# A change to a kernel

A Trainium2 kernel in raw Bass. Each change is traced through the code before it is run; then its result is given, and at the end why.

## The inputs

From the reference program:

~~~python
D_MODEL = 1024
BATCH = 1
SEQ = 512
DEPTH = 1
D_LRU = 1024
LRU_HEADS = 16
LRU_HEAD_DIM = D_LRU // LRU_HEADS
CONV_WIDTH = 4
LRU_C = 8.0
D_POOL = 512
POOL_WINDOWS = (2, 4, 8, 16)
POOL_GROUPS = len(POOL_WINDOWS)
POOL_GROUP_DIM = D_POOL // POOL_GROUPS
D_IN = 2 * D_LRU + D_POOL + 2 * D_MODEL
N_GROUPS = 4
EXPERTS_PER_GROUP = 8
N_EXPERTS = N_GROUPS * EXPERTS_PER_GROUP
TOP_K_EXPERT = 2
D_EXPERT = 512
EXPERT_BLOCK = 256
PLE_DIM = 256
EPS = 1e-6
kernel_name = "hybrid_rglru_pool_hmoe_ple"
_drawn_inputs = setup_inputs
def setup_inputs(seed: int = 0) -> dict:
    key = jax.random.key(seed)
    ks = jax.random.split(key, 32)
    L, D = DEPTH, D_MODEL
    nrm = lambda k, shape, scale: jax.random.normal(k, shape, jnp.float32) * scale
    a_lo, a_hi = 0.9 ** (1.0 / LRU_C), 0.999 ** (1.0 / LRU_C)
    a0 = jax.random.uniform(ks[9], (L, D_LRU), jnp.float32, a_lo, a_hi)
    return {
        "x": nrm(ks[0], (BATCH, SEQ, D), 1.0),
        "p": nrm(ks[1], (DEPTH, BATCH, SEQ, PLE_DIM), 1.0),
        "norm_mix_g": 1.0 + nrm(ks[2], (L, D), 0.05),
        "w_in": nrm(ks[3], (L, D, D_IN), D ** -0.5),
        "conv_w": nrm(ks[4], (L, CONV_WIDTH, D_LRU), CONV_WIDTH ** -0.5),
        "conv_b": nrm(ks[5], (L, D_LRU), 0.02),
        "w_rg": nrm(ks[6], (L, LRU_HEADS, LRU_HEAD_DIM, LRU_HEAD_DIM), LRU_HEAD_DIM ** -0.5),
        "b_rg": nrm(ks[7], (L, D_LRU), 0.02),
        "w_ig": nrm(ks[8], (L, LRU_HEADS, LRU_HEAD_DIM, LRU_HEAD_DIM), LRU_HEAD_DIM ** -0.5),
        "b_ig": nrm(ks[10], (L, D_LRU), 0.02),
        "lru_lambda": jnp.log(a0) - jnp.log1p(-a0),
        "w_pool": nrm(ks[11], (L, POOL_GROUPS, POOL_GROUP_DIM, POOL_GROUP_DIM), POOL_GROUP_DIM ** -0.5),
        "pool_scale": 1.0 + nrm(ks[12], (L, D_POOL), 0.05),
        "w_up_a": nrm(ks[13], (L, D_LRU, D), D_LRU ** -0.5),
        "w_up_b": nrm(ks[14], (L, D_POOL, D), D_POOL ** -0.5),
        "w_out": nrm(ks[15], (L, D, D), D ** -0.5),
        "norm_ffn_g": 1.0 + nrm(ks[16], (L, D), 0.05),
        "w_router_group": nrm(ks[17], (L, D, N_GROUPS), D ** -0.5),
        "b_router_group": nrm(ks[18], (L, N_GROUPS), 0.01),
        "w_router_expert": nrm(ks[19], (L, D, N_EXPERTS), D ** -0.5),
        "b_router_expert": nrm(ks[20], (L, N_EXPERTS), 0.01),
        "w_gate_e": nrm(ks[21], (L, N_EXPERTS, D, D_EXPERT), D ** -0.5),
        "w_up_e": nrm(ks[22], (L, N_EXPERTS, D, D_EXPERT), D ** -0.5),
        "w_down_e": nrm(ks[23], (L, N_EXPERTS, D_EXPERT, D), D_EXPERT ** -0.5),
        "norm_ple_g": 1.0 + nrm(ks[24], (L, D), 0.05),
        "w_ple": nrm(ks[25], (L, PLE_DIM, D), PLE_DIM ** -0.5),
        "w_ple_gate": nrm(ks[26], (L, D, D), D ** -0.5),
        "final_norm_g": 1.0 + nrm(ks[27], (D,), 0.05),
    }
def setup_inputs(seed=0):
    import zlib
    import numpy as np
    out = dict(_drawn_inputs(seed))
    spreads = {}
    factors = {'b_rg': 23.68,
     'b_ig': 17.827,
     'b_router_group': 3.137,
     'b_router_expert': 3.835,
     'norm_ple_g': 6.846}
    for name, (base, spread) in spreads.items():
        noise = np.random.default_rng([zlib.crc32(name.encode()), seed]).standard_normal(out[name].shape)
        drawn = base * np.exp(spread * noise) if base else spread * noise
        out[name] = __import__('jax').numpy.asarray(drawn.astype(out[name].dtype))
    for name, factor in factors.items():
        out[name] = (out[name] * factor).astype(out[name].dtype)
    return out
~~~

## The kernel

This version passes the check below. Parts that the changes do not touch are left out, as marked.

~~~python
from contextlib import ExitStack
import concourse.bass as bass
from concourse import mybir
ALU = mybir.AluOpType
ACT = mybir.ActivationFunctionType
AX = mybir.AxisListType
F32 = mybir.dt.float32
F32R = mybir.dt.float32r
BF16 = mybir.dt.bfloat16
I32 = mybir.dt.int32
U32 = mybir.dt.uint32
P = 128
# ... lines 13 to 20 left out
C = 64
BIG = 1e30
def build(nc, x, p, norm_mix_g, w_in, conv_w, conv_b, w_rg, b_rg, w_ig, b_ig, lru_lambda, w_pool, pool_scale,
          w_up_a, w_up_b, w_out, norm_ffn_g, w_router_group, b_router_group, w_router_expert, b_router_expert,
          w_gate_e, w_up_e, w_down_e, norm_ple_g, w_ple, w_ple_gate, final_norm_g, out):
    _, S, D = x.shape
    TT = S // P
    KD = D // P
    NX = conv_w.shape[2] // P
    NB = w_up_b.shape[1] // P
    NG = b_router_group.shape[1]
    NE = b_router_expert.shape[1]
    PG = NE // NG
    FE = w_gate_e.shape[3]
    KF = FE // P
    KP = p.shape[3] // P
    NL = NG + NE
    HALF = D // 2
    FAR = 4096
    PAIRS = NE // 2
    TEAM = 4
    TEAMS = NE // TEAM
    assert NE % 4 == 0 and S == 512 and D == 1024
    loads = [(which, e) for which in range(2) for e in range(2)]
    for first in range(2, NE, 2):
        loads += [(which, e) for which in range(2) for e in (first, first + 1)] + [(2, first - 2), (2, first - 1)]
# ... lines 47 to 64 left out
    y_rows = nc.dram_tensor("expert_rows", [2 * S, D], F32, kind="Internal").ap()
    ctx = ExitStack()
    with ctx:
# ... lines 68 to 84 left out
        gain = sb("gain", [P, D])
        junk = sb("junk", [P, D])
        h1 = r1[:, :].rearrange("p (i d) -> p i d", i=TT)
# ... lines 88 to 90 left out
        def h1T(i):
            return (r4[:, 0:D], gain[:, :])[i % 2].rearrange("p (k t) -> p k t", k=KD)
# ... lines 93 to 115 left out
        def high_half(n, h):
            return block_half(slot_r[1 + 2 * (n % 2)][:, :], h)
        def whole_half(n, h):
            return block_half(ring[:, 2 + 2 * (n % 2), :], h)
        def low_half(n, h):
            return block_half(slot_r[2 + 2 * (n % 2)][:, :], h)
        def gate_b(j):
            return ring[:, 7, (4 + j) * S:(5 + j) * S] if j < 4 else merged[:, j, :]
        def gate_a(j):
            return (junk, gain)[j % 4 // 2][:, (j % 2) * S:(j % 2 + 1) * S]
        def yrow(m):
            return (r1[:, 3 * D:4 * D], r4[:, 0:D])[m % 2]
        def xT(k):
            return (gain, junk)[k // 4][:, k % 4 * TEAM * C:(k % 4 + 1) * TEAM * C]
        def rows_high(i):
            return r2_r[:, i * D:(i + 1) * D].rearrange("p (k q) -> p k q", k=KD)
        def rows_low(i):
            return (r4_r[:, D:2 * D] if i == 0 else r1_r[:, (i - 1) * D:i * D]).rearrange("p (k q) -> p k q", k=KD)
        def h1_by_k(i):
            return h1[:, i, :].rearrange("p (q k) -> p k q", k=KD)
# ... lines 136 to 141 stand in the diff
        tap = lambda j, c: prm[:, j * NX + c:j * NX + c + 1]
        col = lambda row, c: prm[:, row * NX + c:row * NX + c + 1]
        lam = prm[:, 7 * NX:8 * NX]
        spt = sb("spt", [P, 6, NX])
        decay = sb("decay", [P, NX])
        ident = sb("ident", [P, P])
        before = sb("before", [P, P], BF16)
        ones = sb("ones", [P, P], BF16)
        iota = sb("iota", [P, C])
        token = sb("token", [P, TT])
        rcount = sb("rcount", [P, PAD])
        eps = sb("eps", [P, 1])
        ssq = sb("ssq", [P, 4 * TT])
        std = sb("std", [P, 4 * TT])
        rstd = sb("rstd", [P, 4 * TT])
        wrt = sb("wrt", [P, KD, NL])
        brt = sb("brt", [P, NL])
        lg = sb("lg", [P, TT, NL])
        gain_col = sb("gain_col", [P, KD])
        g4 = sb("g4", [P, 4, TT, NG])
        t4 = sb("t4", [P, 12, TT])
        def by_expert(at):
            return at.rearrange("p (i e) -> p i e", i=TT)
        el = by_expert(sig[:, 0:TT * NE])
        cand = by_expert(sig[:, TT * NE:2 * TT * NE])
        routed = by_expert(sig[:, 2 * TT * NE:3 * TT * NE])
        oh1 = by_expert(sig[:, 3 * TT * NE:4 * TT * NE])
        oh2 = by_expert(hT[:, 0, :])
# ... lines 170 to 174 left out
        row_i = sb("row_i", [P, PAIRS], U32)
        factor = sb("factor", [P, PAIRS, 2])
        bank = [ctx.enter_context(nc.psum_tensor(f"bank{b}", [P, 512], F32)) for b in range(8)]
# ... lines 178 to 181 left out
        gain_in = sem("gain_in")
# ... lines 183 to 252 left out
        xT_ready = sem("xT_ready")
# ... lines 254 to 256 left out
        row_ready = sem("row_ready")
        gate_psum = sem("gate_psum")
        gate_up_psum = sem("gate_up_psum")
# ... lines 260 to 262 left out
        hT_psum = sem("hT_psum")
        hT_ready = sem("hT_ready")
        y_psum = sem("y_psum")
        y_stored = sem("y_stored")
        rows_taken = sem("rows_taken")
        scattered = [sem(f"scattered{b}") for b in range(2)]
        row_free = sem("row_free")
# ... lines 270 to 276 left out
        h2_ready = sem("h2_ready")
# ... lines 278 to 296 left out
        def split_high(act, n, h):
            act.wait_ge(half_in[n % 2][h], 16 * sum(1 for m, g in halves if m <= n and m % 2 == n % 2 and g == h))
            nc.scalar.activation(high_half(n, h), whole_half(n, h), ACT.Copy).then_inc(high_ready, 1)
# ... lines 300 to 304 left out
        def gate_low(eng, api, step):
            h, ks = gate_steps[step]
            eng.wait_ge(pg_high_ready, step + 1)
            api.tensor_tensor(gate_part("low", h)[:, ks, :], gate_part("whole", h)[:, ks, :], gate_part("high", h)[:, ks, :],
                              ALU.subtract).then_inc(pg_low_ready, 1)
# ... lines 310 to 313 left out
        def lows_at(n, h):
            at = [x for x in halves if low_engine[x] == low_engine[n, h]]
            return low_ready[low_engine[n, h]], at.index((n, h)) + 1
        def wslot(n, k):
            return expert_slots[n % LEAD].rearrange("p (k f) -> p k f", k=k)
        wple = ring[:, 2, 0:KP * D].rearrange("p (k n) -> p k n", k=KP)
        p_rows = ring[:, 2, KP * D:KP * D + TT * KP * P].rearrange("p (i n) -> p i n", i=TT)
        pT = ring[:, 2, KP * D + TT * KP * P:KP * D + 2 * TT * KP * P].rearrange("p (k t) -> p k t", k=KP)
        def y_back(i, k):
            at = (2 * (i % 2) + k) * D
            return ring[:, 7 - 4 * (i // 2), at:at + D]
        ple = ring[:, 4, :].rearrange("p (i d) -> p i d", i=TT)
        u3 = r2[:, :].rearrange("p (i d) -> p i d", i=TT)
        u3T_high = slot_r[1][:, :].rearrange("p (k t) -> p k t", k=KD)
        u3T_low = slot_r[2][:, :].rearrange("p (k t) -> p k t", k=KD)
        psig = r4[:, 0:2 * HALF].rearrange("p (b d) -> p b d", b=2)
        final_gain = r4[:, 2 * HALF:4 * HALF]
# ... lines 331 to 337 left out
        def _(sp):
# ... lines 339 to 342 left out
            def load_expert(n):
                which, e = loads[n]
                if which < 2:
                    src = (w_gate_e, w_up_e)[which][0, e].rearrange("(p k) n -> p (k n)", p=P)
# ... lines 347 to 349 left out
            def load_half(n, h, landed_):
                which, e = loads[n]
                src = (w_gate_e, w_up_e, w_down_e)[which][0, e].rearrange("(p k) n -> p (k n)", p=P)
# ... lines 353 to 372 left out
            for n, h in halves:
# ... lines 374 to 381 left out
                if (n, h) == (FIRST_OUT, 1):
                    for i in range(TT):
                        sp.dma_start(h1[:, i, :], x[0, i * P:(i + 1) * P, :]).then_inc(x_back[i], 16)
# ... lines 385 to 390 left out
            def load_gate(step):
                h, ks = gate_steps[step]
                sp.dma_start(gate_part("whole", h)[:, ks, :], wg[:, ks, h * HALF:(h + 1) * HALF]).then_inc(pg_in[step], 16)
            rounds = sp.value_load(rounds_i[0:1, 0:1], min_val=1, max_val=S // C)
            final = sp.snap(rounds * PAIRS - PAIRS)
            with sp.Fori(0, rounds) as r:
                n0 = sp.snap(r * PAIRS)
                def wait_expert_read(n):
                    which, e = loads[n]
                    sp.wait_ge((gate_psum, gate_up_psum, y_psum)[which], n0 + (e // 2 + 1))
# ... lines 401 to 426 left out
            sp.wait_ge(row_free, rounds * PAIRS + 2)
# ... lines 428 to 432 left out
            for q in range(2 * TT):
                i, part = q // 2, slice((q % 2) * HALF, (q % 2 + 1) * HALF)
# ... lines 435 to 438 left out
        def _(pool):
# ... lines 440 to 456 left out
            nc.gpsimd.iota(iota[:, :], pattern=[[1, C]], base=0, channel_multiplier=0,
# ... lines 458 to 491 left out
            rounds = pool.value_load(rounds_i[0:1, 0:1], min_val=1, max_val=S // C)
            pool.sem_inc(row_free, 2)
            last_row = pool.to_reg(2 * S - 1)
            def release_row(n0, m):
                pool.wait_ge(scattered[m % 2], n0 * 8 + 16 * (m // 2 + 1))
                pool.sem_inc(row_free, 1)
            with pool.Fori(0, rounds) as r:
                n0 = pool.snap(r * PAIRS)
                for m in range(PAIRS):
                    pool.wait_ge(y_stored, n0 * 2 + (2 * m + 4))
                    pool.sem_inc(rows_taken, 1)
                    nc.gpsimd.indirect_dma_start(
                        out=y_rows, out_offset=bass.IndirectOffsetOnAxis(ap=row_i[:, m:m + 1], axis=0),
                        in_=yrow(m), in_offset=None, bounds_check=last_row,
# ... lines 506 to 508 left out
                release_row(n0, PAIRS - 1)
        @block.scalar
        def _(act):
# ... lines 512 to 517 left out
            act.dma_start(gain[:, :], norm_mix_g[0].partition_broadcast(P)).then_inc(gain_in, 16)
            def norm(q, src):
                after(nc.scalar.activation(junk[:, :], src, ACT.Square, accum_out=ssq[:, q:q + 1]))
                nc.scalar.activation(std[:, q:q + 1], ssq[:, q:q + 1], ACT.Sqrt, bias=eps[:, 0:1],
                                     scale=1.0 / D).then_inc(std_done, 1)
            def copy_transposed(q, dst, banks):
                i, h = q // 2, q % 2
                act.wait_ge(ut_psum, q + 1)
                dst_k = dst[:, 4 * h:4 * h + 4, (i % TT) * P:(i % TT + 1) * P]
                nc.scalar.activation(dst_k, bank[banks[q % 4]][:, :].rearrange("p (k t) -> p k t", k=4),
                                     ACT.Copy).then_inc(ut_ready, 1)
            act.wait_ge(const_ready, 1)
            after(nc.scalar.activation(std[:, 0:1], eps[:, :], ACT.Sqrt))
            for i in range(TT):
                act.wait_ge(x_in[i], 16)
                norm(i, xin[:, i, :])
                if i >= 2:
                    copy_transposed(2 * i - 4, uT_high, (4, 5, 6, 7))
                    copy_transposed(2 * i - 3, uT_high, (4, 5, 6, 7))
            split_high(act, 0, 0)
            for q in range(2 * TT - 4, 2 * TT):
                copy_transposed(q, uT_high, (4, 5, 6, 7))
            split_high(act, 0, 1)
            act.wait_ge(decay_arg, 1)
            nc.scalar.activation(spt[:, 1, :], spt[:, 0, :], ACT.Exp, scale=-1.0).then_inc(decay_exp, 1)
            split_high(act, 1, 0)
            def conv_tap(c):
# ... lines 545 to 549 left out
                nc.scalar.activation(xc[:, c % 4, :], bank[t % 4][:, :], ACT.Identity, bias=col(4, c),
                                     scale=tap(3, c)).then_inc(conv_base, 1)
            def lru_gates(c):
# ... lines 553 to 560 left out
                nc.scalar.activation(lru_t[:, b, :], lru_t[:, b, :], ACT.Tanh, scale=decay[:, c:c + 1]).then_inc(tanh_ready, 1)
                act.wait_ge(tanh_ready, c + 1)
                act.wait_ge(sqrt_free, c + 1)
                nc.scalar.activation(lru_t[:, b, :], lru_t[:, b, :], ACT.Sqrt, scale=-4.0).then_inc(sqrt_ready, 1)
            def pool_copy(g):
                t = position["xb", g]
                act.wait_ge(tile_done, t + 1)
                nc.scalar.activation(xbp[:, g, PAD:W], bank[t % 4][:, :], ACT.Copy).then_inc(xb_copied, 1)
            def gelu(c):
# ... lines 570 to 576 left out
                nc.scalar.activation(gel[:, b, :], gel[:, b, :], ACT.Sigmoid, scale=GELU_SCALE).then_inc(gsig_ready, 1)
            def ha_split(c):
# ... lines 579 to 581 left out
                nc.scalar.activation(ha_high(c), ha[:, c, :], ACT.Copy).then_inc(ha_high_ready, 1)
            def pool_scaled(g):
                act.wait_ge(mixed, g + 1)
                nc.scalar.activation(hb_high[:, g, :], bank[4 + g][:, :], ACT.Copy,
                                     scale=prm[:, 8 * NX + g:8 * NX + g + 1]).then_inc(hb_ready, 1)
# ... lines 587 to 597 left out
            def merged_split(j):
                act.wait_ge(merged_sum, j + 1)
                nc.scalar.activation(merged_high[:, j, :], merged[:, j, :], ACT.Copy).then_inc(merged_high_ready, 1)
# ... lines 601 to 622 left out
            def row_norm(i):
                after(nc.scalar.activation(junk[:, :], h1[:, i, :], ACT.Square, accum_out=ssq[:, TT + i:TT + i + 1]))
                nc.scalar.activation(std[:, TT + i:TT + i + 1], ssq[:, TT + i:TT + i + 1], ACT.Sqrt, bias=eps[:, 0:1],
                                     scale=1.0 / D).then_inc(row_std_done, 1)
            def copy_row_half(i, h):
                act.wait_ge(rows_psum, 2 * i + h + 1)
                if i >= 2:
                    act.wait_ge(logits_psum, i - 1)
                nc.scalar.activation(h1T(i)[:, 4 * h:4 * h + 4, :],
                                     bank[4 + (2 * i + h) % 3][:, :].rearrange("p (k t) -> p k t", k=4),
                                     ACT.Copy).then_inc(rows_ready, 1)
            def row_high(i):
                nc.scalar.activation(rows_high(i), h1_by_k(i), ACT.Copy).then_inc(rows_high_ready, 1)
            for i in range(TT - 1):
                act.wait_ge(h1_ready, TT + i + 1)
                row_norm(i)
                copy_row_half(i, 0)
                copy_row_half(i, 1)
                row_high(i)
            copy_row_half(TT - 1, 0)
            act.wait_ge(h1_ready, 2 * TT)
            row_norm(TT - 1)
            row_high(TT - 1)
            act.wait_ge(gdiff_ready, 1)
# ... lines 647 to 655 stand in the diff
                act.wait_ge(gate_psum, n0 + (m + 1))
# ... lines 657 to 673 stand in the diff
                h, ks = gate_steps[step]
                act.wait_ge(pg_in[step], 16)
                nc.scalar.activation(gate_part("high", h)[:, ks, :], gate_part("whole", h)[:, ks, :],
                                     ACT.Copy).then_inc(pg_high_ready, 1)
            def copy_ple(q):
                act.wait_ge(ple_psum, q + 1)
                nc.scalar.activation(ple[:, q // 2, (q % 2) * HALF:(q % 2 + 1) * HALF], ple_bank(q)[:, :],
                                     ACT.Copy).then_inc(ple_ready, 1)
            act.wait_ge(pT_psum, 1)
            nc.scalar.activation(pT[:, 0, :], bank[6][:, :], ACT.Copy).then_inc(pT0_ready, 1)
# ... lines 684 to 702 stand in the diff
                    act.wait_ge(h3_ready, q - 1)
                nc.scalar.activation(psig[:, q % 2, :], bank[q % 4][:, :], ACT.Sigmoid).then_inc(pg_sig, 1)
                i, part = q % TT, slice(q // TT * HALF, (q // TT + 1) * HALF)
                n = 3 * TT + i
                if q < TT:
                    act.wait_ge(h3_ready, q + 1)
                    nc.scalar.activation(junk[:, part], h1[:, i, part], ACT.Square,
                                         accum_out=ssq[:, n:n + 1]).then_inc(half_square, 1)
                else:
                    after(nc.scalar.activation(std[:, n:n + 1], eps[:, :], ACT.Sqrt))
                    act.wait_ge(h3_ready, q + 1)
                    after(nc.scalar.activation(junk[:, part], h1[:, i, part], ACT.Square, accum_out=ssq[:, i:i + 1]))
                    act.wait_ge(half_bias, i + 1)
                    nc.scalar.activation(std[:, n:n + 1], ssq[:, i:i + 1], ACT.Sqrt, bias=rstd[:, i:i + 1],
                                         scale=1.0 / D).then_inc(std_done, 1)
        @block.vector
        def _(dve):
            v = nc.vector
            steps = 0
            def after(ins):
# ... lines 723 to 737 left out
            dve.wait_ge(gain_in, 16)
# ... lines 739 to 826 left out
            def residual(q):
# ... lines 828 to 830 left out
                res = h1[:, i, h * HALF:(h + 1) * HALF]
# ... lines 832 to 837 left out
            def first_max(scores, n, best, index, cands, onehot):
                after(v.tensor_reduce(best, scores, AX.X, ALU.max))
                after(v.tensor_tensor(cands, scores, bc(best, n), ALU.is_equal))
                after(v.scalar_tensor_tensor(out=cands, in0=cands, scalar=-float(C),
# ... lines 842 to 845 left out
            def route(half):
                at = slice(2 * half, 2 * half + 2)
# ... lines 848 to 851 left out
                first_max(lg[:, at, 0:NG], NG, t4[:, 0, at], t4[:, 1, at], g4[:, 1, at, :], g4[:, 2, at, :])
                el_g = el[:, at, :].rearrange("p i (g e) -> p i g e", g=NG)
                after(v.tensor_scalar(g4[:, 1, at, :], g4[:, 2, at, :], 2 * BIG, -BIG, ALU.mult, ALU.add))
                after(v.tensor_tensor(el_g, lg[:, at, NG:NL].rearrange("p i (g e) -> p i g e", g=NG),
                                      g4[:, 1, at, :].unsqueeze(3).to_broadcast([P, 2, NG, PG]), ALU.min))
                first_max(el[:, at, :], NE, t4[:, 2, at], t4[:, 3, at], cand[:, at, :], oh1[:, at, :])
                after(v.scalar_tensor_tensor(out=el[:, at, :], in0=oh1[:, at, :], scalar=-2 * BIG, in1=el[:, at, :],
                                             op0=ALU.mult, op1=ALU.add))
                first_max(el[:, at, :], NE, t4[:, 4, at], t4[:, 5, at], cand[:, at, :], oh2[:, at, :])
                v.tensor_tensor(routed_bf[:, at, :], oh1[:, at, :], oh2[:, at, :], ALU.add).then_inc(routed_ready, 1)
                v.tensor_tensor(routed[:, at, :], oh1[:, at, :], oh2[:, at, :], ALU.add).then_inc(routed_ready, 1)
            def find_places(half):
                at = slice(2 * half, 2 * half + 2)
                dve.wait_ge(places_psum, half + 1)
                dve.wait_ge(routed_ready, 2 * half + 2)
                after(v.scalar_tensor_tensor(out=cand[:, at, :],
                                             in0=bank[1 + half][:, 0:2 * NE].rearrange("p (i e) -> p i e", i=2),
                                             scalar=1.0, in1=routed[:, at, :], op0=ALU.add, op1=ALU.mult))
                after(v.tensor_scalar(place[:, 0:NE, at].rearrange("p e i -> p i e"), cand[:, at, :], -1.0, None, ALU.add))
                make_pick(0, at)
            def make_pick(team, at=slice(0, TT)):
                n = at.stop - at.start
                where = place[:, TEAM * team:TEAM * (team + 1), at].rearrange("p e i -> p i e")
                v.tensor_tensor(pick[:, at, :, :], iota[:, :].unsqueeze(1).unsqueeze(1).to_broadcast([P, n, TEAM, C]),
                                where.unsqueeze(3).to_broadcast([P, n, TEAM, C]), ALU.is_equal).then_inc(pick_ready, 1)
# ... lines 877 to 923 left out
            v.tensor_scalar(rounds_i[:, :], t4[:, 0, 0:1], 1.0 / C, 0.5 - 0.5 / C, ALU.mult, ALU.add).then_inc(rounds_ready, 1)
# ... lines 925 to 932 left out
            info_row = info[:, 0:NE, :, 0].rearrange("p e i -> p i e")
            info_gate = info[:, 0:NE, :, 1].rearrange("p e i -> p i e")
            after(v.tensor_tensor(cand[:, :, :], oh1[:, :, :], bc(t4[:, 10, :], NE), ALU.mult))
            after(v.tensor_tensor(el[:, :, :], oh2[:, :, :], bc(t4[:, 11, :], NE), ALU.mult))
            v.tensor_tensor(info_gate, cand[:, :, :], el[:, :, :], ALU.add).then_inc(info_made, 1)
            v.scalar_tensor_tensor(out=info_row, in0=oh2[:, :, :], scalar=float(S), in1=bc(token[:, :], NE),
                                   op0=ALU.mult, op1=ALU.add).then_inc(info_made, 1)
            def take_info(n0, m):
                dve.wait_ge(info_psum, n0 + (m // 2 * 2 + 2))
                got = bank[5][:, m % 2 * 4:m % 2 * 4 + 3]
                v.tensor_copy(factor[:, m, :], got[:, 1:3]).then_inc(factor_ready, 1)
                v.tensor_scalar(row_i[:, m:m + 1], got[:, 0:1], row_base[:, 0:1], None, ALU.add).then_inc(row_ready, 1)
            def make_hidden(n0, m):
                dve.wait_ge(sig_ready, n0 + (m + 1))
                v.scalar_tensor_tensor(out=sig[:, :], in0=bank[2][:, :], scalar=factor[:, m, 1:2], in1=sig[:, :], op0=ALU.mult,
                                       op1=ALU.mult).then_inc(gated, 1)
                dve.wait_ge(gated, n0 + (m + 1))
                dve.wait_ge(gate_up_psum, n0 + (m + 1))
                v.scalar_tensor_tensor(out=sig[:, :], in0=bank[3][:, :], scalar=factor[:, m, 1:2], in1=sig[:, :], op0=ALU.mult,
                                       op1=ALU.mult).then_inc(hidden_ready, 1)
# ... lines 953 to 964 stand in the diff
            with dve.Fori(0, rounds) as r:
                n0 = dve.snap(r * PAIRS)
                for team in range(TEAMS):
                    take_info(n0, 2 * team)
                    take_info(n0, 2 * team + 1)
                    if team == TEAMS - 1:
                        v.tensor_scalar(place[:, :, :], place[:, :, :], -float(C), None, ALU.add).then_inc(next_round, 1)
                        dve.wait_ge(next_round, r + 1)
# ... lines 973 to 981 stand in the diff
            dve.wait_ge(row_free, rounds * PAIRS + 1)
# ... lines 983 to 990 stand in the diff
                if k == 0:
# ... lines 992 to 1013 stand in the diff
            for q in range(2 * TT):
                h, i = q // TT, q % TT
                cols = slice(h * HALF, (h + 1) * HALF)
                dve.wait_ge(pg_sig, q + 1)
                after(v.tensor_tensor(psig[:, q % 2, :], psig[:, q % 2, :], ple[:, i, cols], ALU.mult))
                v.tensor_tensor(h1[:, i, cols], h1[:, i, cols], psig[:, q % 2, :], ALU.add).then_inc(h3_ready, 1)
                if h == 0:
                    dve.wait_ge(half_square, i + 1)
                    v.tensor_scalar(rstd[:, i:i + 1], ssq[:, 3 * TT + i:3 * TT + i + 1], 1.0 / D, EPS, ALU.mult,
                                    ALU.add).then_inc(half_bias, 1)
                if h == 1:
                    dve.wait_ge(h3_ready, q + 1)
                    for g in range(2):
                        part = slice(g * HALF, (g + 1) * HALF)
                        if g == 0:
                            dve.wait_ge(std_done, 2 * TT + i + 1)
                            after(v.reciprocal(rstd[:, 3 * TT + i:3 * TT + i + 1], std[:, 3 * TT + i:3 * TT + i + 1]))
                        v.scalar_tensor_tensor(out=u3[:, i, part], in0=h1[:, i, part],
                                               scalar=rstd[:, 3 * TT + i:3 * TT + i + 1], in1=final_gain[:, part],
                                               op0=ALU.mult, op1=ALU.mult).then_inc(final_ready, 1)
        @block.tensor
        def _(pe):
            def mm(*a, **k):
                return nc.tensor.matmul(*a, **k)
# ... lines 1038 to 1053 left out
            def lru_gates(c):
# ... lines 1055 to 1059 left out
                for w in range(2):
                    ins = mm(bank[4 + 2 * (c % 2) + w][:, :], diag[:, c, w, :], xc[:, c % 4, :], start=True, stop=True)
                ins.then_inc(gates_psum, 1)
            def mix(g):
# ... lines 1064 to 1066 left out
                mm(bank[4 + g][:, :], wpool[:, g, :], xbp[:, g, PAD:W], start=True, stop=True).then_inc(mixed, 1)
# ... lines 1068 to 1073 left out
            def transpose_h1(i):
                pe.wait_ge(h1_ready, TT + i + 1)
                for h in range(2):
# ... lines 1077 to 1079 left out
                    for k in range(4):
                        ins = nc.tensor.transpose(bank[4 + q % 3][:, k * P:(k + 1) * P],
                                                  h1[:, i, :].rearrange("p (q k) -> p k q", k=KD)[:, 4 * h + k, :], ident[:, :])
                    ins.then_inc(rows_psum, 1)
            def logits(i):
# ... lines 1085 to 1089 left out
                for k in range(KD):
                    ins = mm(bank[7 if i < 2 else 0][:, i * 64:i * 64 + NL], h1T(i)[:, k, :], wrt[:, k, :],
                             start=(k == 0), stop=(k == KD - 1))
                ins.then_inc(logits_psum, 1)
            def places(half):
                pe.wait_ge(routed_ready, 2 * half + 1)
                for i in range(2 * half, 2 * half + 2):
                    dst = bank[1 + half][:, i % 2 * NE:(i % 2 + 1) * NE]
                    ins = mm(dst, before[:, :], routed_bf[:, i, :], start=True, stop=(i == 0))
                    for j in range(i):
                        ins = mm(dst, ones[:, :], routed_bf[:, j, :], start=False, stop=(j == i - 1))
                if half == 1:
                    for i in range(TT):
                        ins = mm(bank[2][:, 2 * NE:3 * NE], ones[:, :], routed_bf[:, i, :], start=(i == 0), stop=(i == TT - 1))
                ins.then_inc(places_psum, 1)
            for t, (kind, c) in enumerate(tiles):
# ... lines 1106 to 1117 left out
                for g in range(k_tiles // 4):
                    for part in ("high", "low"):
                        for k in range(4 * g, 4 * g + 4):
# ... lines 1121 to 1129 left out
                            w = (high_half if part == "high" else low_half)(n, g)[:, k % 4, :]
                            for factor, x_ in enumerate(moving[kind][0:2 if part == "high" else 1]):
                                flags = dict(start=(k == 0 and part == "high" and factor == 0),
                                             stop=(k == k_tiles - 1 and part == "low"))
                                if kind == "out":
                                    ins = mm(dst, x_(k)[:, (c % TT) * P:(c % TT + 1) * P], w, **flags)
                                else:
                                    ins = mm(dst, w[:, (t % 4) * P:(t % 4 + 1) * P], x_(k), **flags)
                ins.then_inc(tile_done, 1)
                if kind == "out" and TT < c < 2 * TT - 1:
                    logits(c - TT - 1)
                if t >= LAG and tiles[t - LAG][0] == "xa":
                    lru_gates(tiles[t - LAG][1])
                if t // 4 == FIRST_MERGE and t % 4 < 2:
                    mix(2 * (t % 4))
                    mix(2 * (t % 4) + 1)
            def gather_k(dst, k, i, parts=(rows_high, rows_low), **flags):
                for part in parts:
                    ins = mm(dst[:, k % 2 * TEAM * C:(k % 2 + 1) * TEAM * C],
                             part(i)[:, k, :],
# ... lines 1150 to 1161 stand in the diff
                for i in range(TT):
                    for e in (2 * m, 2 * m + 1):
                        ins = mm(bank[5][e % 2 * C:(e % 2 + 1) * C, m % 2 * 4:m % 2 * 4 + 3], pick[:, i, e % TEAM, :].bitcast(F32),
                                 info[:, e, i, :], start=(i == 0), stop=(i == TT - 1))
                ins.then_inc(info_psum, 1)
            def wait_landed(r, n):
                first, round_ = landed(n)
                pe.wait_ge(slot_full[n % LEAD], r * round_ + first)
            def gate_or_up(r, n0, m, which):
                experts = (2 * m, 2 * m + 1)
                for e in experts:
                    wait_landed(r, load_of[which, e])
                if which == 0 and m >= 1:
                    pe.wait_ge(hidden_ready, n0 + m)
                for k in range(KD):
                    if which == 0 and m % 2 == 0:
                        pe.wait_ge(xT_ready, n0 * 4 + (4 * m + k + 1))
                    for e in experts:
                        w = wslot(load_of[which, e], KD)
                        ins = mm(bank[2 + which][e % 2 * C:(e % 2 + 1) * C, :], xT(k)[:, e % TEAM * C:(e % TEAM + 1) * C], w[:, k, :],
                                 start=(k == 0), stop=(k == KD - 1))
                    if (m, which, k) == (0, 0, KD // 2 - 1):
                        ins.then_inc(half_used, 1)
                ins.then_inc(gate_up_psum if which else gate_psum, 1)
            def down(r, n0, m):
                experts = (2 * m, 2 * m + 1)
                pe.wait_ge(y_stored, n0 * 2 + (2 * m + 2))
                pe.wait_ge(hT_ready, n0 + (m + 1))
                if m == PAIRS - 1:
                    pe.wait_ge(last_half, r * 32 + 32)
                for k in range(KF):
                    if k == (KF // 2 if m == PAIRS - 1 else 0):
                        for e in experts:
# ... lines 1195 to 1201 stand in the diff
                pe.wait_ge(hidden_ready, n0 + (m + 1))
                if m >= 1:
                    pe.wait_ge(hT_ready, n0 + m)
                for k in range(KF):
                    ins = nc.tensor.transpose(bank[4][:, k * P:(k + 1) * P], sig[:, :].rearrange("p (q k) -> p k q", k=KF)[:, k, :],
                                              ident[:, :])
                ins.then_inc(hT_psum, 1)
            pe.wait_ge(const_ready, 7)
            places(0)
            transpose_h1(TT - 1)
            logits(TT - 2)
            logits(TT - 1)
            pe.wait_ge(pick_ready, 1)
            pe.wait_ge(rows_high_ready, 2)
            pe.wait_ge(rows_low_ready, 2)
            for k in range(KD):
                for i in range(2):
                    gather_k(bank[4 + k // 2], k, i, start=(i == 0 and k % 2 == 0), stop=False)
            places(1)
# ... lines 1221 to 1223 left out
            for k in range(KD):
                gather_k(bank[4 + k // 2], k, TT - 2, start=False, stop=False)
                gather_k(bank[4 + k // 2], k, TT - 1, (rows_high,), start=False, stop=False)
            pe.wait_ge(rows_low_ready, TT)
            for k in range(KD):
                ins = gather_k(bank[4 + k // 2], k, TT - 1, (rows_low,), start=False, stop=(k % 2 == 1))
                if k % 2 == 1:
                    ins.then_inc(xT_psum, 1)
            pe.wait_ge(rounds_ready, 1)
            rounds = pe.value_load(rounds_i[0:1, 0:1], min_val=1, max_val=S // C)
            with pe.Fori(0, rounds) as r:
                n0 = pe.snap(r * PAIRS)
                for team in range(TEAMS):
                    gate_or_up(r, n0, 2 * team, 0)
                    if team == 0:
                        pe.wait_ge(info_made, 3)
                    else:
                        pe.wait_ge(row_ready, n0 + 2 * team)
                    gather_info(2 * team)
                    gather_info(2 * team + 1)
                    gate_or_up(r, n0, 2 * team, 1)
# ... lines 1245 to 1256 stand in the diff
            for i in range(TT):
                for k in range(KP):
                    ins = nc.tensor.transpose(bank[6 + k][:, i * P:(i + 1) * P], p_rows[:, i, k * P:(k + 1) * P], ident[:, :])
            ins.then_inc(pT_psum, 1)
            def transpose_u3(i):
                transpose_rows(2 * (TT + i), u3, (4, 5, 6, 7))
                transpose_rows(2 * (TT + i) + 1, u3, (4, 5, 6, 7))
            pe.wait_ge(y_stored, rounds * NE + 2)
            pe.wait_ge(row_ready, rounds * PAIRS)
            pe.wait_ge(pT0_ready, 1)
            pe.wait_ge(pT1_ready, 1)
            for i in range(TT):
                for h in range(2):
                    q = 2 * i + h
                    if q >= 6:
                        pe.wait_ge(ple_ready, q - 5)
                    for k in range(KP):
                        ins = mm(ple_bank(q)[:, :], pT[:, k, i * P:(i + 1) * P], wple[:, k, h * HALF:(h + 1) * HALF],
                                 start=(k == 0), stop=(k == KP - 1))
                    ins.then_inc(ple_psum, 1)
            def ple_gate(q):
# ... lines 1278 to 1282 left out
                for k in range(KD):
# ... lines 1284 to 1290 left out
                    for p_, (still, stream) in enumerate(((u3T_high, wh), (u3T_high, wl), (u3T_low, wh))):
                        ins = mm(bank[q % 4][:, :], still[:, k, cols], stream, start=(k == 0 and p_ == 0),
# ... lines 1293 to 1322 left out
~~~

## The check

Each version is built for the chip and then run in the instruction-level simulator with its race detector on. The run must end, and the outputs must be finite and agree with the reference within bounds. A version can fail by a data race, a semaphore race, a deadlock, NaN or inf, wrong values, a read of memory that it has not written, or a refusal by the build. The simulator fills memory that was never written with NaN and refuses most reads of bytes that still belong to an earlier tile.

## Change 1, to the kernel above

~~~diff
--- before.py
+++ after.py
@@ -136,6 +136,8 @@
         pick = sb("pick", [P, TT, TEAM, C], F32R)
         hT = sb("hT", [P, KF, 2 * C])
         sig = sb("sig", [P, FE])
+        def hidden_T(m):
+            return hT[:, :, :] if m < PAIRS - 1 else sig[:, :].rearrange("p (k c) -> p k c", k=KF)
         vecs = sig[:, 0:P]
         NV = 8 * NX + NB
         prm = sb("prm", [P, NV])
@@ -647,9 +649,9 @@
             nc.scalar.activation(g4[:, 3, :, :], g4[:, 0, :, :], ACT.Exp).then_inc(gexp_ready, 1)
             act.wait_ge(ediff_ready, 1)
             nc.scalar.activation(t4[:, 7, :], t4[:, 6, :], ACT.Exp).then_inc(eexp_ready, 1)
-            def copy_xT(at, k, bank_):
+            def copy_xT(at, k):
                 act.wait_ge(xT_psum, at + (k // 2 + 1))
-                nc.scalar.activation(xT(k), bank_[:, k % 2 * TEAM * C:(k % 2 + 1) * TEAM * C], ACT.Copy,
+                nc.scalar.activation(xT(k), bank[4 + k // 2][:, k % 2 * TEAM * C:(k % 2 + 1) * TEAM * C], ACT.Copy,
                                      scale=gain_col[:, k:k + 1]).then_inc(xT_ready, 1)
             def sigmoid(n0, m):
                 act.wait_ge(factor_ready, n0 + (m + 1))
@@ -657,17 +659,26 @@
                 if m >= 1:
                     act.wait_ge(hT_psum, n0 + m)
                 nc.scalar.activation(sig[:, :], bank[2][:, :], ACT.Sigmoid, scale=factor[:, m, 1:2]).then_inc(sig_ready, 1)
+            def scale_y(n0, m):
+                act.wait_ge(y_psum, n0 + (m + 1))
+                act.wait_ge(row_free, n0 + (m + 1))
+                nc.scalar.activation(yrow(m)[:, HALF:D], bank[1][:, :], ACT.Copy, scale=factor[:, m, 0:1]).then_inc(y_stored, 1)
             for k in range(KD):
-                copy_xT(0, k, bank[4 + k // 2])
+                copy_xT(0, k)
             act.wait_ge(rounds_ready, 1)
             rounds = act.value_load(rounds_i[0:1, 0:1], min_val=1, max_val=S // C)
             with act.Fori(0, rounds) as r:
                 n0 = act.snap(r * PAIRS)
                 for team in range(TEAMS):
                     sigmoid(n0, 2 * team)
+                    if team >= 1:
+                        scale_y(n0, 2 * team - 1)
                     sigmoid(n0, 2 * team + 1)
+                    act.wait_ge(gate_up_psum, n0 + (2 * team + 2))
                     for k in range(KD):
-                        copy_xT(n0 * 2 + KD // 2 * (team + 1), k, bank[6 + k // 2 % 2])
+                        copy_xT(n0 * 2 + KD // 2 * (team + 1), k)
+                    scale_y(n0, 2 * team)
+                scale_y(n0, PAIRS - 1)
             act.wait_ge(xT_ready, rounds * (KD * TEAMS) + KD)
             act.dma_start(gain[:, :], norm_ple_g[0].partition_broadcast(P)).then_inc(gain_in, 16)
             def gate_high(step):
@@ -684,19 +695,26 @@
             for step in range(4):
                 gate_high(step)
             after(nc.scalar.activation(std[:, 2 * TT:2 * TT + 1], eps[:, :], ACT.Sqrt))
+            def norm_h2(i):
+                act.wait_ge(h2_ready, i + 1)
+                norm(2 * TT + i, h1[:, i, :])
+            def copy_u3T(i):
+                copy_transposed(2 * (TT + i), u3T_high, (4, 5, 6, 7))
+                copy_transposed(2 * (TT + i) + 1, u3T_high, (4, 5, 6, 7))
             for q in range(4):
                 copy_ple(q)
-            for i in range(TT):
-                act.wait_ge(h2_ready, i + 1)
-                norm(2 * TT + i, h1[:, i, :])
-                if i == 0:
-                    copy_ple(4)
-                    copy_ple(5)
-                copy_transposed(2 * (TT + i), u3T_high, (4, 5, 6, 7))
-                copy_transposed(2 * (TT + i) + 1, u3T_high, (4, 5, 6, 7))
-                if i == 0:
-                    copy_ple(6)
-                    copy_ple(7)
+            norm_h2(0)
+            copy_ple(4)
+            copy_ple(5)
+            norm_h2(1)
+            copy_ple(6)
+            copy_ple(7)
+            copy_u3T(0)
+            copy_u3T(1)
+            norm_h2(2)
+            copy_u3T(2)
+            norm_h2(3)
+            copy_u3T(3)
             for q in range(2 * TT):
                 act.wait_ge(pg_psum, q + 1)
                 if q >= 2:
@@ -953,12 +971,10 @@
             def scale_y(n0, m):
                 dve.wait_ge(y_psum, n0 + (m + 1))
                 dve.wait_ge(row_free, n0 + (m + 1))
-                for h in range(2):
-                    v.tensor_scalar(yrow(m)[:, h * HALF:(h + 1) * HALF], bank[h][:, :], factor[:, m, 0:1], None,
-                                    ALU.mult).then_inc(y_stored, 1)
+                v.tensor_scalar(yrow(m)[:, 0:HALF], bank[0][:, :], factor[:, m, 0:1], None, ALU.mult).then_inc(y_stored, 1)
             def copy_hT(n0, m):
                 dve.wait_ge(hT_psum, n0 + (m + 1))
-                v.tensor_copy(hT[:, :, :], bank[4][:, :].rearrange("p (k c) -> p k c", k=KF)).then_inc(hT_ready, 1)
+                v.tensor_copy(hidden_T(m), bank[4][:, :].rearrange("p (k c) -> p k c", k=KF)).then_inc(hT_ready, 1)
             dve.wait_ge(rounds_ready, 1)
             dve.sem_inc(y_stored, 2)
             rounds = dve.value_load(rounds_i[0:1, 0:1], min_val=1, max_val=S // C)
@@ -973,9 +989,12 @@
                     make_pick((team + 1) % TEAMS)
                     for m in (2 * team, 2 * team + 1):
                         make_hidden(n0, m)
+                        if m == PAIRS - 1:
+                            copy_hT(n0, m)
                         if m >= 1:
                             scale_y(n0, m - 1)
-                        copy_hT(n0, m)
+                        if m < PAIRS - 1:
+                            copy_hT(n0, m)
                 scale_y(n0, PAIRS - 1)
             dve.wait_ge(pT_psum, 1)
             v.tensor_copy(pT[:, 1, :], bank[7][:, :]).then_inc(pT1_ready, 1)
@@ -983,8 +1002,6 @@
             for i in reversed(range(TT)):
                 v.tensor_tensor(h1_by_k(i), rows_high(i), rows_low(i), ALU.add).then_inc(h1_restored, 1)
                 dve.wait_ge(h1_restored, TT - i)
-            gate_low(dve, v, 0)
-            gate_low(dve, v, 1)
             def add_choice(i, k):
                 dve.wait_ge(y_in[k][i], 16)
                 ins = v.tensor_tensor(h1[:, i, :], h1[:, i, :], y_back(i, k), ALU.add)
@@ -992,22 +1009,31 @@
                     after(ins)
                 else:
                     ins.then_inc(h2_ready, 1)
-            add_choice(0, 0)
-            add_choice(0, 1)
-            dve.wait_ge(gain_in, 32)
-            for i in range(TT):
-                if i == 0:
-                    add_choice(1, 0)
+            def add_y(i):
+                add_choice(i, 0)
+                add_choice(i, 1)
+            def normalise_u3(i):
                 normalise(TT + i, 2 * TT + i, h1[:, i, :], u3[:, i, :])
-                if i == 0:
-                    add_choice(1, 1)
-                elif i + 1 < TT:
-                    add_choice(i + 1, 0)
-                    add_choice(i + 1, 1)
+            def split_u3(i):
                 uT_split(2 * (TT + i), u3T_high, u3T_low)
                 uT_split(2 * (TT + i) + 1, u3T_high, u3T_low)
-                if i >= 2:
-                    gate_low(dve, v, i)
+            add_y(0)
+            add_y(1)
+            dve.wait_ge(gain_in, 32)
+            normalise_u3(0)
+            gate_low(dve, v, 0)
+            normalise_u3(1)
+            split_u3(0)
+            gate_low(dve, v, 1)
+            add_y(2)
+            split_u3(1)
+            normalise_u3(2)
+            add_y(3)
+            split_u3(2)
+            normalise_u3(3)
+            gate_low(dve, v, 2)
+            split_u3(3)
+            gate_low(dve, v, 3)
             dve.wait_ge(h2_ready, TT)
             dve.wait_ge(ple_ready, 2 * TT)
             dve.wait_ge(final_gain_in, 16)
@@ -1150,12 +1176,10 @@
                              pick[:, i, :, :].rearrange("p e c -> p (e c)"), start=flags["start"] and part is rows_high,
                              stop=flags["stop"] and part is rows_low)
                 return ins
-            def gather(at):
+            def gather():
                 for k in range(KD):
-                    if k >= 4 and k % 2 == 0:
-                        pe.wait_ge(xT_ready, at + (k - 2))
                     for i in range(TT):
-                        ins = gather_k(bank[6 + k // 2 % 2], k, i, start=(i == 0), stop=(i == TT - 1))
+                        ins = gather_k(bank[4 + k // 2], k, i, start=(i == 0), stop=(i == TT - 1))
                     if k % 2 == 1:
                         ins.then_inc(xT_psum, 1)
             def gather_info(m):
@@ -1195,7 +1219,7 @@
                             wait_landed(r, load_of[2, e])
                     for h in range(2):
                         for e in experts:
-                            ins = mm(bank[h][e % 2 * C:(e % 2 + 1) * C, :], hT[:, k, e % 2 * C:(e % 2 + 1) * C],
+                            ins = mm(bank[h][e % 2 * C:(e % 2 + 1) * C, :], hidden_T(m)[:, k, e % 2 * C:(e % 2 + 1) * C],
                                      wslot(load_of[2, e], KF)[:, k, h * HALF:(h + 1) * HALF], start=(k == 0), stop=(k == KF - 1))
                 ins.then_inc(y_psum, 1)
             def transpose_hidden(n0, m):
@@ -1245,12 +1269,18 @@
                     if team >= 1:
                         down(r, n0, 2 * team - 1)
                     transpose_hidden(n0, 2 * team)
-                    for which in range(2):
-                        gate_or_up(r, n0, 2 * team + 1, which)
+                    gate_or_up(r, n0, 2 * team + 1, 0)
                     pe.wait_ge(pick_ready, r * TEAMS + (team + 3))
-                    gather(n0 * 4 + KD * (team + 1))
-                    down(r, n0, 2 * team)
+                    pe.wait_ge(hT_ready, n0 + (2 * team + 1))
+                    pe.wait_ge(row_ready, n0 + (2 * team + 2))
+                    gather()
+                    gate_or_up(r, n0, 2 * team + 1, 1)
+                    if team < TEAMS - 1:
+                        down(r, n0, 2 * team)
+                    pe.wait_ge(xT_ready, n0 * 4 + (KD * (team + 1) + 2))
                     transpose_hidden(n0, 2 * team + 1)
+                    if team == TEAMS - 1:
+                        down(r, n0, 2 * team)
                 down(r, n0, PAIRS - 1)
             pe.wait_ge(xT_ready, rounds * (KD * TEAMS) + KD)
             pe.wait_ge(ple_in, 32)
~~~

### Trace

1. Hunks in order.
- `hidden_T(m)`: `hT` for m < 15, `sig` seen as [P, 4, 128] for m = 15.
- ACT `copy_xT` now reads `bank[4 + k // 2]`, so banks 4 to 7. A new ACT `scale_y` reads bank 1 and writes the upper half of `yrow`, with `y_stored`, `row_free` and `y_psum`. The ACT loop has a new order and a `gate_up_psum` wait.
- ACT tail: `norm_h2`, `copy_ple`, `copy_u3T` reordered.
- DVE `scale_y` keeps bank 0 only; `copy_hT` targets `hidden_T(m)`; for m = 15 it comes before `scale_y(14)`.
- DVE tail: `gate_low`, `add_y`, `normalise_u3`, `split_u3` reordered.
- PE `gather` uses banks 4 to 7 without inner waits; `down` reads `hidden_T(m)`; the PE team order changes, with waits on `hT_ready`, `row_ready` and `xT_ready`.

2. Shapes. FE=512, KF=4, so `"p (k c) -> p k c"` on `sig` gives c=128=2C, matching bank 4 and the `hT` indexing. `sig` and `hT` are both fp32. The ACT Copy with a [P,1] scale reads PSUM and writes SBUF, which is legal. No new tensor is allocated.

3. Does `y_stored`, now raised by two engines, still identify its increments? DVE starts it at 2; each m adds one from DVE and one from ACT. Pool needs 2m+4, `down(m)` needs 2m+2 (plus n0*2). Suppose DVE runs ahead: its store for m+1 needs `y_psum` m+2, so `down(m+1)`, which itself needs 2m+4, meaning both halves of 0..m. No engine can substitute an early increment for a missing one. ACT cannot precede `dve.sem_inc(y_stored, 2)`, since `down(0)` needs value 2. The end wait `rounds * NE + 2` is 32 per round plus 2, and 16 pairs give 32.

4. Is bank 1 safe between ACT reads and PE writes? `down(m+1)` waits for 2m+4, so ACT's read of m is complete. DVE uses bank 0 and ACT bank 1, so no collision there.

5. `yrow` upper half on ACT: `row_free` >= n0+m+1 is waited. For m=0 and 1 the initial 2 suffices; m=2 needs the release of row 0, which follows `scattered`. `yrow(0)` overlays h1's fourth block; its earlier readers, among them PE transposes, ACT `row_high` and the row splits, are all before PE's initial gathers (`rows_low_ready` TT), hence before `y_psum`. `factor[:, m, 0:1]` is ready because `sigmoid(m)` on ACT waited `factor_ready`. The next overwrite of slot m is one round later, behind PE work that waited on `y_stored` in `down`.

6. Bank 4 has three uses. Team t: `transpose_hidden(2t)` writes it, DVE copies with `hT_ready` = n0+2t+1, and gather waits `pe.wait_ge(hT_ready, n0 + (2 * team + 1))`. ACT copies k=0,1. Then transpose(2t+1) waits `xT_ready` n0*4 + 8(t+1)+2. In round 0, team 0: 8 initial copies, so 10 is k=0 and 1 of this team. Team 7: 64 before, 66 wanted. Agrees. Next round's `transpose_hidden(0)` has no own `hT_ready` wait, but `down(15)` waited `hT_ready` n0+16, so DVE's read is over.

7. Bank 5: info and gather k=2,3. Gather waits `row_ready` n0+2t+2, both `take_info` calls. The `factor` copy is earlier on the same DVE queue; could its read still be under way? `hT_ready` 2t+1 also intervenes: `copy_hT(2t)` follows `sig_ready`, and ACT's sigmoid waited `factor_ready` for 2t. For 2t+1 the copy precedes the `row_ready` instruction on a strict FIFO, as the Trainium skill states for VectorE, with several DVE instructions in between before `copy_hT`. The other way, the next team's `gather_info` follows `gate_or_up(2t+2, 0)`, whose k=7 wait is n0*4+8(t+1)+8: all ACT copies. For team 0 of a later round the same wait covers team 7's copies. Banks 6 and 7 close by this wait too.

8. Accumulation flags: each k starts at i=0, `rows_high`, and finishes before the next k. The odd k's start clears bits over the bank, but the even k is complete and its data stays, as the Trainium skill says of `first_mm`.

9. Is xT overwritten early? ACT waits `gate_up_psum` n0+2t+2 before copies, and `gate_or_up(2t+1, 1)` is the last reader of this team's xT. `xT_psum` target: n0*2+4(t+1)+k//2+1; 4 initial, 4 per team, 32 per round. Agrees.

10. `pick`: gather still waits `pick_ready`, and the next `make_pick` follows `take_info` of the next team, whose `info_psum` comes after the gather on PE.

11. `sig` as the transposed buffer for m=15. `copy_hT(15)` waits `hT_psum` n0+16, so the transpose's read of `sig` is done. `down(15)` waits `hT_ready` n0+16. The next writer is the next round's `sigmoid(0)`, with no `hT_psum` wait; ACT's preceding `scale_y(n0, PAIRS - 1)` waits `y_psum` n0+16, so the read is finished. `hT` for 14 is read by `down(14)` while `copy_hT(15)` writes elsewhere; `copy_hT(0)` of the next round follows DVE's `scale_y(14)`. For middle m, `copy_hT(m)` follows `scale_y(m-1)`.

12. Deadlock, middle team t. PE: gate 2t, info, up 2t, down 2t-1, transpose 2t, gate 2t+1, gather, up 2t+1, down 2t, xT wait, transpose 2t+1. ACT: sigmoid 2t, y 2t-1, sigmoid 2t+1, copies, y 2t. DVE: hidden 2t, y 2t-1, hT 2t, hidden 2t+1, y 2t, hT 2t+1. Down 2t needs both y of 2t-1, earlier on both queues. The xT wait needs nothing of PE's later than up 2t+1. Last team: transpose 15 before down 14; DVE copies 15 before y 14. Consistent. Expert consumption order is unchanged, down 14 still following up 15, so the loader is not turned round; `last_half` increments are left out but concern only loads.

13. Tail. ACT: ple 0-3, norm 0, ple 4-5, norm 1, ple 6-7, u3T 0, u3T 1, norm 2. DVE: add 0, 1, normalise 0, low 0, normalise 1, split 0, low 1, add 2, split 1, normalise 2. Norm 1 needs only add 1; split 0 needs u3T 0; norm 2 needs add 2, which needs u3T 0 through split 0; u3T 1 is before norm 2 on ACT and needs normalise 1. No cycle. `h2_ready`, `std_done`, `ut_ready`, `pg_low_ready` keep their order of increments. `gate_low` 0 and 1 come before normalise 2, and 2 before split 3. The PE tail's order and `ple_bank` are left out. PE interleaving `ple_gate(q)` after transpose q or q+1 still finds split q and steps 0, 1 supplied.

14. Buffers in the tail: `u3` overwrites `rows_high` after the four `h1_restored` waits; u3T writes follow PE transposes, after the ple matmuls in the printed order up to the gap. PE's waits `y_stored`, `row_ready` and `xT_ready` cover banks 0, 1, 4 and 5 before the ple matmuls.

15. Weighing: no fault found. The riskiest new access is `copy_hT(15)` into `sig` with `sigmoid(0)` of the next round behind it, closed by `act.wait_ge(y_psum, n0 + (m + 1))` in ACT's `scale_y(15)`. What remains is the unprinted PE tail. The forecast is a pass.

Verdict before the run: it passes the check (chance of passing: 87 in 100).

### Result

The version passed the check. It also gave the right result on a Trainium2 chip.

## Why change 1 passed

A near version failed with a data race:

~~~text
RaceCondition: Single-core race (core 0)
READ(hT) without proper synchronization with prior op WRITE(hT) which is DVE instruction #395, but this READ is only synchronized with DVE instructions through #394.
Prior Instruction I-2458 : DVE TensorCopy wait:S[hT_psum]>=R[DVE_tmp_2427] out=[dt.float32@hT_set:[[512, 128], [1, 512]]] in=[dt.float32@bank4_set:[[512, 128], [1, 512]]]  update:S[hT_ready]++1
[cut]
~~~

From that version to this one:

~~~diff
--- before.py
+++ after.py
@@ -137,4 +137,6 @@
         hT = sb("hT", [P, KF, 2 * C])
         sig = sb("sig", [P, FE])
+        def hidden_T(m):
+            return hT[:, :, :] if m < PAIRS - 1 else sig[:, :].rearrange("p (k c) -> p k c", k=KF)
         vecs = sig[:, 0:P]
         NV = 8 * NX + NB
@@ -973,5 +975,5 @@
             def copy_hT(n0, m):
                 dve.wait_ge(hT_psum, n0 + (m + 1))
-                v.tensor_copy(hT[:, :, :], bank[4][:, :].rearrange("p (k c) -> p k c", k=KF)).then_inc(hT_ready, 1)
+                v.tensor_copy(hidden_T(m), bank[4][:, :].rearrange("p (k c) -> p k c", k=KF)).then_inc(hT_ready, 1)
             dve.wait_ge(rounds_ready, 1)
             dve.sem_inc(y_stored, 2)
@@ -1218,5 +1220,5 @@
                     for h in range(2):
                         for e in experts:
-                            ins = mm(bank[h][e % 2 * C:(e % 2 + 1) * C, :], hT[:, k, e % 2 * C:(e % 2 + 1) * C],
+                            ins = mm(bank[h][e % 2 * C:(e % 2 + 1) * C, :], hidden_T(m)[:, k, e % 2 * C:(e % 2 + 1) * C],
                                      wslot(load_of[2, e], KF)[:, k, h * HALF:(h + 1) * HALF], start=(k == 0), stop=(k == KF - 1))
                 ins.then_inc(y_psum, 1)
~~~

The delicate place is the last pair of a round. In team `TEAMS - 1`, PE issues `transpose_hidden(n0, 2 * team + 1)` (pair 15) before `down(r, n0, 2 * team)` (pair 14), and DVE runs `copy_hT(n0, 15)` before `scale_y(n0, 14)`. The copy of pair 15 therefore no longer waits for `y_psum` of pair 14, while `down(14)` waits only for `hT_ready` n0+15.

`hidden_T(m)` keeps this right: pair 15 goes to `sig`, so `hT` still holds pair 14. `sig` is free because the copy waits `hT_psum` n0+16, after the transpose has read it. Its next writer, `sigmoid` of the next round, follows ACT's `scale_y(n0, PAIRS - 1)`, which waits `y_psum` n0+16.

The near version copied every pair into `hT`. Its message names a DVE TensorCopy from `bank4` into `hT` and a READ(hT) synchronised one DVE instruction short of it. That read is likely a `down(14)` matmul; the printed part does not name it.

In the kernel before the change, `down(14)` preceded the transpose of pair 15 on PE, and `scale_y(14)`, with its `y_psum` wait, preceded `copy_hT(15)` on DVE. The rule, that when one engine writes and another engine reads the same buffer the later access needs a wait covering the earlier one, comes from the message and the semaphore counts in the code.

The trace in hindsight. The forecast was right. Step 11 decided it: "`hT` for 14 is read by `down(14)` while `copy_hT(15)` writes elsewhere", together with the `sig` chain through `hT_psum` and ACT's `scale_y` of pair 15. Step 15 named the copy of pair 15 into `sig` as the riskiest access, because of the next round's `sigmoid(0)`; the near version's message shows another hazard, the one on `hT` that step 11 had cleared.

Recounting the `y_stored`, `xT_ready`, `xT_psum` and `gate_up_psum` targets gives the values stated. 

Steps 12 to 14 rested partly on left-out lines: the `last_half` increments, `ple_bank` and the PE tail. The passing run settles these doubts for the simulator's check; the right result on the chip came from a separate run.

To carry over. When a change moves the production of one pair's operand ahead of the previous pair's consumer, check that the two do not share a buffer, and that the buffer taken instead is free until its next writer in the following round.
